# A change to a kernel

A Trainium2 kernel in raw Bass. Each change is traced through the code before it is run; then its result is given, and at the end why.

## The inputs

From the reference program:

~~~python
D_MODEL = 1024
BATCH = 1
SEQ = 512
DEPTH = 2
GRID_W = 64
CTX_LEN = 256
HEAD_DIM = 64
MIX_HALF = D_MODEL // 2
N_MOD = 9
D_FF = ((8 * D_MODEL // 3 + 127) // 128) * 128
EPS = 1e-6
ROPE_THETA = 10000.0
NEG = -1e30
N_EVEN = (DEPTH + 1) // 2
N_ODD = DEPTH // 2
A_HEADS = MIX_HALF // HEAD_DIM
A_KV_HEADS = A_HEADS // 4
WINDOW = 128
A_BLOCK = 128
A_W = A_HEADS * HEAD_DIM
A_KV = A_KV_HEADS * HEAD_DIM
B_GROUPS = MIX_HALF // HEAD_DIM
B_CHUNK = 128
B_W = B_GROUPS * HEAD_DIM
EVEN_SPLIT = [A_W, A_W + A_KV, A_W + 2 * A_KV, A_W + 2 * A_KV + B_W]
EVEN_IN = A_W + 2 * A_KV + 2 * B_W
EVEN_MIX = A_W + B_W
POOL_WINDOWS = (2, 4, 8, 16)
C_GROUPS = len(POOL_WINDOWS)
C_W = MIX_HALF
C_GROUP_W = C_W // C_GROUPS
D_HEADS = MIX_HALF // HEAD_DIM
D_W = D_HEADS * HEAD_DIM
NA_ROWS = 8
NA_COLS = 16
ODD_SPLIT = [C_W, C_W + D_W, C_W + 2 * D_W]
ODD_IN = C_W + 3 * D_W
ODD_MIX = C_W + D_W
DEPTH_2 = 1
HEAD_DIM_2 = 128
DN_HEADS = D_MODEL // 256
CONV_WIDTH = 4
CHUNK = 64
def setup_inputs(seed=0):
    out = dict(first_inputs(seed))
    for name, value in second_inputs(seed + 1).items():
        if name != "x":
            out[name + "_2"] = value
    return out
def setup_inputs(seed=0):
    import zlib
    import numpy as np
    out = dict(_drawn_inputs(seed))
    spreads = {}
    factors = {'ctx': 2.836,
     'a_q_gain': 8.0,
     'a_k_gain': 8.0,
     'a_sink': 8.0,
     'b_v_gain': 7.67,
     'b_bias': 3.44,
     'c_scale': 2.851,
     'd_q_gain': 8.0,
     'd_k_gain': 8.0,
     'd_rpb': 8.0,
     'norm_w_2': 5.685,
     'dn_dt_bias_2': 8.0,
     'dn_norm_w_2': 8.0,
     'q_norm_w_2': 8.0,
     'k_norm_w_2': 8.0}
    for name, (base, spread) in spreads.items():
        noise = np.random.default_rng([zlib.crc32(name.encode()), seed]).standard_normal(out[name].shape)
        drawn = base * np.exp(spread * noise) if base else spread * noise
        out[name] = jnp.asarray(drawn.astype(out[name].dtype))
    for name, factor in factors.items():
        out[name] = (out[name] * factor).astype(out[name].dtype)
    return out
~~~

## The kernel

This version passes the check below. Parts that the changes do not touch are left out, as marked.

~~~python
import concourse.bass as bass
from concourse import mybir
import math
import numpy as np
from contextlib import ExitStack
P = 128
D = 1024
KD = D // P
TX, TC = 512, 256
T = TX + TC
TZ = T + 2
ZROW = T + 64
# ... lines 13 to 18 left out
FORMED = (1, 2)
# ... lines 20 to 25 left out
UNITS = 7
# ... lines 27 to 55 left out
        self.n, self.stage, self.k = n, stage, k
# ... lines 57 to 64 left out
        self.first = k == 0 and stage.name.endswith("up0")
        self.made = (3, 4, 2) if k == 1 and stage.name.endswith("up0") else (0, 1, 2)
        self.order = (0, 1, 2, 3, 4, 6, 5) if self.first else tuple(range(UNITS))
def plan():
    stages = []
    for f in range(4):
        for i, (_, pairs) in enumerate(PARTS[f]):
            up = (pairs, KD, "formed") if f in FORMED else (2 * pairs, KD, "full+" if f < 3 else "x")
            stages += [Stage(f"ffn{f}_up{i}", *up),
                       Stage(f"ffn{f}_down{i}", KD, pairs, "full" if f < 3 else "own_x")]
        if f == 0:
            stages += [Stage("ev_qkv", 7, KD, "full+"), Stage("ev_uv", 8, KD, "full+"),
                       Stage("ev_out", 8, KD, "full")]
# ... lines 78 to 88 left out
def stream(stages):
# ... lines 90 to 96 left out
    def mods_beside(s, k):
# ... lines 98 to 101 left out
        formed = s.name[:4] in [f"ffn{f}" for f in FORMED]
# ... lines 103 to 115 left out
def build(nc, t):
    f32, f32r = mybir.dt.float32, mybir.dt.float32r
    ALU, ACT, AX = mybir.AluOpType, mybir.ActivationFunctionType, mybir.AxisListType
    STAGES = plan()
    ST = {s.name: s for s in STAGES}
    TILES, ADA, MODS = stream(STAGES)
    PROD, NTILES = TILES[ADA_START:], len(TILES)
    ctx = ExitStack()
    with ctx:
# ... lines 125 to 314 left out
        f_made, snapped, f_read, f_gate, f_silu = [S(x) for x in
            ("weight_forms_made", "products_copied", "products_read", "gates_scaled", "gates_silu")]
        n_sd, NORM_OF_FFN = S("norm_sd"), [0, 2, 3, 5]
        def done(n, step=None):
            tile = TILES[n]
            return tile.p + (tile.steps if step is None else tile.order.index(step) + 1)
        DR, SILU, last_in, slot, banks = {}, {}, {}, 1, {}
        DUOS = []
        READS, COPIES = [0], [0]
        for tile in PROD:
            if isinstance(tile, Pair):
                s = tile.s = len(DUOS)
                DUOS.append(tile)
# ... lines 328 to 359 left out
            if tile.stage.name == "od_out" and tile.k in (2, 3, 4):
                slot, first_slot = (2, slot) if tile.k == 2 else (3, first_slot) if tile.k == 3 else (1 - slot, None)
                if tile.k == 4:
                    slot = TILES[tile.n - 4].slot
# ... lines 364 to 389 left out
        class Load:
# ... lines 391 to 395 left out
            def raw(self, a=0, b=None):
                at = self.at % WMAX
                return raw[:, self.at // WMAX, at + a:at + (self.words if b is None else b)]
            def lo(self, a=0, b=None):
                at = self.at % WMAX
                return rawl[:, self.at // WMAX, at + a:at + (self.words if b is None else b)]
        def down_of_formed(stage):
            return stage.name[:4] in [f"ffn{f}" for f in FORMED] and "_down" in stage.name
# ... lines 404 to 430 left out
        SPLITS, OWN, SUMS_AT = {}, {}, {}
        for tile, a, b in zip(PROD, PROD[1:] + [None], PROD[2:] + [None, None]):
# ... lines 433 to 438 left out
            if tile.stage is ST["ffn2_down5"] and b.stage is ST["od_in_x"]:
                SPLITS[n] = [(b.n, 0), (b.n + 1, 0)] if b.k == 0 else []
            before = TILES[tile.stage.n[-1] + 1] if tile.stage.n[-1] + 1 < NTILES else None
            if isinstance(before, Pair):
                sums, units = ((6, {6: (0, 1), 7: (2, 3)}) if tile.stage is ST["ev_out"] else
                               (1, {1: (0, 1), 2: (2, 3)}) if before.first else (2, {4: (0, 1), 6: (2, 3)}))
                SPLITS[n] += [(before.n, i) for i in units.get(tile.k, ())]
                if tile.k == sums:
                    SUMS_AT[n] = before.s
# ... lines 448 to 450 left out
        for tile in PROD:
            if isinstance(tile, Pair):
                OWN[tile.n] = [4, 5, 6] if TILES[tile.n - 1].stage is not tile.stage else []
# ... lines 454 to 471 left out
        for n, beside in MODS.items():
            tile = TILES[n]
# ... lines 474 to 481 left out
        def acc(n, a, b):
            at = TILES[n].slot * TILES[n].stage.pitch + TILES[n].stage.origin
# ... lines 484 to 491 left out
        def load_tile(sp, n, src):
            tile = TILES[n]
# ... lines 494 to 521 left out
            eng.wait_ge(raw_loaded[load.half], load.landed)
        def unit_raw(n, i):
            tile = TILES[n]
            if i in (1, 2, 3):
                return made_w[:, tile.made[i - 1], :]
            load = tile.up if i in (4, 6) else tile.gate
            return load.raw(0, UNIT) if i in (0, 4) else load.raw(UNIT, WMAX)
        def unit_lo(n, i):
            tile = TILES[n]
            if i in (1, 2, 3):
                return made_l[:, tile.made[i - 1], :]
            load = tile.up if i in (4, 6) else tile.gate
            return load.lo(0, UNIT) if i in (0, 4) else load.lo(UNIT, WMAX)
        def hi_of(n, i=0):
            tile = TILES[n]
            count = UNIT if isinstance(tile, Pair) else tile.words
            return wh[:, HI_AT[n, i]:HI_AT[n, i] + count]
        def lo_of(n, i=0):
            return unit_lo(n, i) if isinstance(TILES[n], Pair) else TILES[n].load.lo()
        def split_hi(act, n, i=0):
            tile = TILES[n]
            if isinstance(tile, Pair):
                if i in (0, 5, 6):
                    landed(act, tile.up if i == 6 else tile.gate)
                else:
                    act.wait_ge(f_made, 4 * tile.s + {1: 1, 4: 2, 2: 3, 3: 4}[i])
                x = unit_raw(n, i)
            else:
                landed(act, tile.load)
                x = tile.load.raw()
            if HI_WAIT[n, i]:
                act.wait_ge(tile_done, HI_WAIT[n, i])
            nc.scalar.activation(hi_of(n, i), x, ACT.Copy).then_inc(w_hi, 1)
        def split_lo(dve, n, i=0):
            tile = TILES[n]
            dve.wait_ge(w_hi, SPLIT_NO[n, i])
            if isinstance(tile, Pair):
                dve.wait_ge(f_made, 4 * tile.s + (3 if i < 2 else 4))
                x = unit_raw(n, i)
            else:
                x = tile.load.raw()
            nc.vector.tensor_tensor(lo_of(n, i), x, hi_of(n, i), ALU.subtract).then_inc(w_lo, 1)
        def hi_beside(act, n):
            for m, i in SPLITS[n]:
                split_hi(act, m, i)
# ... lines 567 to 573 stand in the diff
                split_lo(dve, m, i)
        def chunk_products(stage, n, q, xh, xl):
            at = TILES[n].slot * stage.pitch
            hi, lo = hi_of(n), lo_of(n)
            segs = ((0, TC, TC), (TC, TX + 2, 512)) if TILES[n].unnormed else stage.segs
            for j, (w, x) in enumerate(((hi, xh), (hi, xl), (lo, xh))):
                for s, e, to in segs:
                    last = nc.tensor.matmul(
                        psum[:, at + to:at + to + e - s],
                        w[:, q * P:(q + 1) * P], x[:, q, s:e],
                        start=(q == 0 and j == 0), stop=(q == stage.chunks - 1 and j == 2))
            return last
        def weights_ready(pe, n):
            pe.wait_ge(w_lo, SPLIT_NO[n, 0])
            if TILES[n].free:
                pe.wait_ge(*TILES[n].free)
        def products(pe, stage, xh, xl, ready=None, side=None, then=None, own_ready=None, freed=None, first=0, early=None, end=None):
            if ready:
                first = 2
                pair = stage.n[0:2]
                for q in range(stage.chunks):
                    ready(q)
                    for n in pair:
                        if q == 0:
                            weights_ready(pe, n)
                        last = chunk_products(stage, n, q, xh, early if early is not None and q < NEARLY else xl)
                        if q == stage.chunks - 1:
                            last.then_inc(tile_done, 1)
                    if side:
                        side(q)
            own = first
            for k in range(first, end or stage.tiles):
                n = stage.n[k]
                weights_ready(pe, n)
                for q in range(stage.chunks):
                    if own_ready and k == own:
                        own_ready(q)
                    last = chunk_products(stage, n, q, xh, xl)
                    if freed and k == stage.tiles - 1 and q < stage.chunks - 1:
                        last.then_inc(freed, 1)
                last.then_inc(tile_done, 1)
                if then:
                    then(k)
        def act_tiles(act, stage, use=None):
            for k, n in enumerate(stage.n):
# ... lines 619 to 625 left out
        def drain_row(dve, stage, n, dst, lead=0):
# ... lines 627 to 637 left out
        def drain_to(dve, stage, dst, lead=0, norm=None, then=None):
            def use(n, k):
                if norm is not None and k == 0:
# ... lines 641 to 645 left out
        def residual(dve, stage, gate, n, k):
            dve.wait_ge(tile_done, done(n))
            for g, s, e, a in stage.parts:
                x, col = acc(n, a, a + e - s), gate(k, g)
                if col is None:
# ... lines 651 to 655 left out
        def drain_residual(dve, stage, gate, norm=None, split=None):
            def use(n, k):
                residual(dve, stage, gate, n, k)
                if k >= 1:
# ... lines 660 to 663 left out
                    if norm is not None:
# ... lines 665 to 674 left out
            if norm is not None:
# ... lines 676 to 753 left out
        def operand_lo(dve, k, c, scale, shifts=None):
            if (c % 4 == 0 if shifts is None else shifts) and k in NORM_SHIFT:
# ... lines 756 to 771 left out
            raw_form, scale = forms(c // 2)[0], norm_scale(k)
            first, second = (EVEN, ODD)[c % 2]
            act.wait_ge(mod_done, MOD_OF_NORM[k])
            nc.scalar.activation(raw_form[:, second, 0:HF], h[:, c, P:TX], ACT.Copy, scale=scale(c, 0))
            nc.scalar.activation(raw_form[:, first, TC:HF], h[:, c, 0:P], ACT.Copy, scale=scale(c, 0))
            nc.scalar.activation(raw_form[:, first, 0:TC], h[:, c, TX:T], ACT.Copy, scale=scale(c, 1)).then_inc(z_in, 1)
        def z_shifts(pool, k, c):
            layer, kind = NORM_SHIFT[k]
            raw_form = forms(c // 2)[0]
            first, second = (EVEN, ODD)[c % 2]
            nc.gpsimd.tensor_copy(raw_form[:, first, HF:FW], mod[:, layer, kind, c, :])
            nc.gpsimd.tensor_copy(raw_form[:, second, HF:FW], mod[:, layer, kind, c, :]).then_inc(z_shift, 1)
        def z_first(dve, k, m):
            x = forms(m)[0]
            dve.wait_ge(z_in, KD * FORM_NORMS[k] + 2 * m + 1)
            dve.wait_ge(z_shift, KD * FORM_NORMS[k] + 2 * m + 1)
            nc.vector.tensor_tensor(x[:, 6], x[:, 5], x[:, UNITS + 1], ALU.subtract).then_inc(z_made, 1)
        def z_sums(dve, k, m):
            x, base = forms(m)[0], 16 * FORM_NORMS[k]
            dve.wait_ge(z_in, KD * FORM_NORMS[k] + 2 * m + 2)
            dve.wait_ge(z_shift, KD * FORM_NORMS[k] + 2 * m + 2)
            nc.vector.tensor_tensor(x[:, 4], x[:, 3], x[:, UNITS + 1], ALU.subtract).then_inc(z_made, 1)
            dve.wait_ge(z_made, base + made_at(k, m, 1))
            nc.vector.scalar_tensor_tensor(x[:, 2], x[:, 6], -1.0, x[:, 3], ALU.mult, ALU.subtract).then_inc(z_made, 1)
            dve.wait_ge(z_made, base + made_at(k, m, 3))
            nc.vector.scalar_tensor_tensor(x[:, 1], x[:, 2], -1.0, x[:, 0], ALU.mult, ALU.subtract).then_inc(z_made, 1)
        def made_at(k, m, i):
            return 4 * m + i
        def z_hi(act, k, m):
            x, z = forms(m)
            act.wait_ge(z_made, 16 * FORM_NORMS[k] + made_at(k, m, 4))
            nc.scalar.activation(z[:, UNITS:2 * UNITS], x[:, 0:UNITS], ACT.Copy).then_inc(n_hi, 1)
        def z_lo(dve, k, m):
            x, z = forms(m)
            dve.wait_ge(z_made, 16 * FORM_NORMS[k] + made_at(k, m, 4))
            dve.wait_ge(n_hi, forms_at(k, m))
            nc.vector.tensor_tensor(z[:, 0:UNITS], x[:, 0:UNITS], z[:, UNITS:2 * UNITS], ALU.subtract).then_inc(n_z, 1)
        def z_group_hi(act, k, g):
            x, z = forms(3)
            a, b = GROUPS[g]
            act.wait_ge(z_made, 16 * FORM_NORMS[k] + made_at(k, 3, (1, 3, 4)[g]))
            nc.scalar.activation(z[:, UNITS + a:UNITS + b], x[:, a:b], ACT.Copy).then_inc(n_hi, 1)
        def z_group_lo(dve, k, g):
            x, z = forms(3)
            a, b = GROUPS[g]
# ... lines 817 to 823 stand in the diff
            f5, f6, f3 = [made_w[:, room, :] for room in pair.made]
            to, x, y, step, made = ((f5, u1, u2, 1, 0), (u1, u1, g1, None, 1), (f6, f5, g1, 2, 1), (f3, f6, g2, 3, 3))[i]
            before = [x.n for x in DUOS[:s] if step and x.made[step - 1] == pair.made[step - 1]]
            landed(dve, pair.up if i == 0 else pair.gate)
            if made:
# ... lines 829 to 835 stand in the diff
                operand_hi(act, k, c)
                square(act, k, c, stage.tokens)
            return use
        def squares_of(act, k, stage):
            def use(n, c):
                act.wait_ge(drained, DR[n])
                square(act, k, c, stage.tokens)
            return use
        def norm_sums(pe, k):
            if k == 0:
                pe.wait_ge(x_sq, 6)
                for a in range(T // P):
                    to = NPS[k] + zcol(a).start
                    last = nc.tensor.matmul(psum[:, to:to + P], ssx[:, a:a + 1].to_broadcast([P, P]), ident[:],
                                            start=True, stop=True)
                last.then_inc(n_sum, 1)
                return
            pe.wait_ge(n_add, KD * k)
            for g, s, e, a in norm_parts(k):
                for i in range(s, e, 256):
                    to = NPS[k] + a + i - s
                    last = nc.tensor.matmul(psum[:, to:to + 256], ones[:], scr[:, SQ_ALL, i:i + 256],
                                            start=True, stop=True)
            last.then_inc(n_sum, 1)
        def norm_first(k):
            return TC if NORM_TOKENS[k] == TX else 0
        def norm_logs(act, k):
            act.wait_ge(n_sum, k + 1)
            at = norm_first(k)
            nc.scalar.activation(rf[:, at:T], psum[:, NPS[k] + at:NPS[k] + T], ACT.Ln,
                                 bias=eps_c[:, 0:1], scale=1.0 / D).then_inc(n_sd, 1)
        def norm_roots(act, k):
            at = norm_first(k)
            act.wait_ge(n_sd, k + 1)
            nc.scalar.activation(rf[:, at:T], rf[:, at:T], ACT.Exp, scale=-0.5).then_inc(n_r, 1)
        def norm_factors(dve, k):
            dve.wait_ge(n_r, k + 1)
        SUMS_BEHIND = {0: 3, 1: 2, 2: 3, 3: 2, 4: 3, 5: 1, 6: 3}
        def beside_first(pe, k):
            return dict(ready=lambda q: pe.wait_ge(n_z, OPERAND_SPLITS[k] + q + 1),
                        side=lambda q: beside(pe, k, q))
        def beside(pe, k, q):
            if k == 0 and q == 0:
                ada_columns(pe, 2)
# ... lines 880 to 933 left out
        def ffn_parts(f):
            return [(ST[f"ffn{f}_up{i}"], ST[f"ffn{f}_down{i}"], f * NJ + at) for i, (at, _) in enumerate(PARTS[f])]
        def ffn_pe(pe, f):
            k = NORM_OF_FFN[f]
            for up, down, pairs in ffn_parts(f):
                if f in FORMED:
# ... lines 940 to 951 left out
        def formed_products(pe, up, norm):
            def step_of(n, step, ms):
                pair = TILES[n]
# ... lines 955 to 972 left out
            for n in up.n:
                if not TILES[n].first:
# ... lines 975 to 981 left out
                pe.wait_ge(*TILES[n].sums_free)
# ... lines 983 to 986 left out
        def formed_act(act, f, up, pairs):
            for k, n in enumerate(up.n):
                pair = TILES[n]
                s, jj = pair.s, pairs + k
                second = s and DUOS[s - 1].first
# ... lines 992 to 996 left out
                def copy(to, step, read, read_first, at=0):
                    other, last = DUOS[s + at], DUOS[s + at - 1] if s + at else None
# ... lines 999 to 1004 left out
                    norm_logs(act, NORM_OF_FFN[f])
                else:
                    for i in OWN[n]:
                        split_hi(act, n, i)
                if not second:
                    copy(s_a, 0, 3, 1)
                if pair.first:
                    norm_roots(act, NORM_OF_FFN[f])
                if not pair.first and not second:
                    copy(s_b, 1, 2, 4)
                paired = len(units) == UNITS
                if paired:
                    split(1)
                if not pair.first:
                    copy(s_u, 2, 1, 5)
                if paired:
                    split(2)
                act.wait_ge(f_gate, now + 1)
                nc.scalar.activation(fgate[:, 1, 0:HF], fgate[:, 1, 0:HF], ACT.Silu,
                                     bias=fgate[:, 1, HF:HF + 1]).then_inc(f_silu, 1)
                split(3)
                if pair.first:
                    copy(s_a, 0, 3, 1, 1)
                act.wait_ge(f_gate, now + 2)
                nc.scalar.activation(fgate[:, 0, 0:TC], fgate[:, 0, 0:TC], ACT.Silu, bias=fgate[:, 0, HF + 1:FW])
                nc.scalar.activation(fgate[:, 0, TC:HF], fgate[:, 0, TC:HF], ACT.Silu,
                                     bias=fgate[:, 0, HF:HF + 1]).then_inc(silu_done, 1)
                act.wait_ge(f_gate, now + 3)
                nc.scalar.activation(fhidh[:, k, HF:T], fup[:, 1, 0:HF], ACT.Copy).then_inc(f_silu, 1)
                split(1)
                if pair.first:
                    copy(s_b, 1, 2, 4, 1)
                act.wait_ge(f_read, READS[s + 1])
                nc.scalar.activation(fhidh[:, k, 0:HF], fup[:, 0, 0:HF], ACT.Copy).then_inc(hid_hi, 1)
                if f == FORMED[0] and k == 1 and pairs == f * NJ:
                    c_rows_act(act, 1)
        def formed_dve(dve, f, up, pairs):
            late = []
            for k, n in enumerate(up.n):
                pair = TILES[n]
                s, jj = pair.s, pairs + k
                bank = lambda step: psum[:, pair.banks[step] * 512:pair.banks[step] * 512 + FW]
                gate, val, r = fgate, fup, (rf[:, 0:HF], rf[:, HF:T])
                before = DUOS[s - 1] if s else pair
                paired = isinstance(TILES[n + 1], Pair)
# ... lines 1050 to 1056 stand in the diff
                    dve.wait_ge(tile_done, done(n, step))
                def add(to, a, b, count):
                    nc.vector.tensor_tensor(to, a, b, ALU.add).then_inc(f_read, 1)
                    dve.wait_ge(f_read, read0 + count)
                def hidden_lo(k, jj, half):
                    at = slice(half * HF, half * HF + HF)
                    if half:
                        dve.wait_ge(f_silu, 2 * s + 2)
                    else:
                        dve.wait_ge(hid_hi, jj + 1)
                    ins = nc.vector.tensor_tensor(fhidl[:, k, at], val[:, half, 0:HF], fhidh[:, k, at], ALU.subtract)
                    if not half:
                        ins.then_inc(hid_done, 1)
                if pair.first:
                    made(0, 1, 2)
                    norm_factors(dve, NORM_OF_FFN[f])
                    ready(2)
                    dve.wait_ge(snapped, COPIES[s] + 1)
                    add(s_u[:], s_a[:], bank(2), 1)
                    add(s_b[:], s_u[:], bank(1), 2)
                    split_lo(dve, *later[0])
                    ready(3)
                    add(gate[:, 1], s_b[:], bank(3), 3)
                else:
                    own = [4, 5, 6] if OWN[n] or before.first else [2, 3, 4, 5, 6]
                    for i in own[:2]:
                        split_lo(dve, n, i)
                    for k0, jj0 in late:
                        hidden_lo(k0, jj0, 0)
                    for i in own[2:]:
                        split_lo(dve, n, i)
                    made(0, 1, 2)
                    ready(3)
                    dve.wait_ge(snapped, COPIES[s] + 3)
                    add(gate[:, 1], bank(3), s_u[:], 1)
                nc.vector.tensor_tensor(gate[:, 1, 0:HF], gate[:, 1, 0:HF], r[1], ALU.mult).then_inc(f_gate, 1)
                made(3)
                if not pair.first:
                    split_lo(dve, *later[0])
                ready(4)
                if pair.first:
                    add(val[:, 1], bank(4), s_b[:], 4)
                    add(val[:, 0], bank(4), s_u[:], 5)
                else:
                    add(val[:, 1], bank(4), s_b[:], 2)
                link(dve, "dve", nc.vector.scalar_tensor_tensor(val[:, 1, 0:HF], val[:, 1, 0:HF], -1.0, r[1],
                                                                ALU.mult, ALU.mult))
                split_lo(dve, *later[1])
                ready(5)
                if pair.first:
                    nc.vector.tensor_copy(gate[:, 0, HF:FW], bank(5)[:, HF:FW])
                    nc.vector.tensor_tensor(gate[:, 0, 0:HF], bank(5)[:, 0:HF], r[0], ALU.mult).then_inc(f_gate, 1)
                    for i in (2, 3):
                        split_lo(dve, n + 1, i)
                else:
                    add(gate[:, 0], bank(5), s_a[:], 3)
                    nc.vector.tensor_tensor(gate[:, 0, 0:HF], gate[:, 0, 0:HF], r[0], ALU.mult).then_inc(f_gate, 1)
                dve.wait_ge(f_silu, 2 * s + 1)
                nc.vector.scalar_tensor_tensor(val[:, 1, 0:HF], val[:, 1, 0:HF], val[:, 1, HF:HF + 1],
                                               gate[:, 1, 0:HF], ALU.subtract, ALU.mult).then_inc(f_gate, 1)
                dve.wait_ge(f_gate, gate0 + 3)
                ready(6)
                if pair.first:
                    add(val[:, 0], bank(6), val[:, 0], 6)
                    up1, shift = val[:, 0, 0:HF], val[:, 0]
                else:
                    up1, shift = bank(6)[:, 0:HF], bank(6)
                link(dve, "dve", nc.vector.scalar_tensor_tensor(val[:, 0, 0:HF], up1, -1.0, r[0], ALU.mult, ALU.mult))
                hidden_lo(k, jj, 1)
                dve.wait_ge(silu_done, jj + 1)
                for part, col in ((slice(0, TC), HF + 1), (slice(TC, HF), HF)):
                    ins = nc.vector.scalar_tensor_tensor(val[:, 0, part], val[:, 0, part], shift[:, col:col + 1],
                                                         gate[:, 0, part], ALU.subtract, ALU.mult)
                ins.then_inc(f_read, 1)
                late = [(k, jj)]
                if not paired:
                    dve.wait_ge(f_read, READS[s + 1])
                    hidden_lo(k, jj, 0)
        def formed_pool(pool, f):
            k = NORM_OF_FFN[f]
            first = DUOS[(f - FORMED[0]) * NJ]
            pool.wait_ge(mod_done, MOD_OF_NORM[k])
            if f == FORMED[0]:
                pool.wait_ge(drained, DR[EO.n[0]])
            else:
# ... lines 1142 to 1149 stand in the diff
                    z_shifts(pool, k, c)
                pool.wait_ge(cb_in, queued(k, NQUEUED))
                c_rows(pool, 1)
        def form_act(act, k, stage):
            after = TILES[stage.n[-1] + 1].n
            in_place = not down_of_formed(stage)
            for c, n in enumerate(stage.n):
                hi_beside(act, n)
                if c in (3, 5, 7):
                    z_hi(act, k, c // 2 - 1)
                if c == KD - 1:
                    if in_place:
                        act.wait_ge(tile_done, done(n))
                        z_forms(act, k, KD - 2)
                    else:
                        z_group_hi(act, k, 0)
                    for i in OWN[after]:
                        split_hi(act, after, i)
                act.wait_ge(drained, DR[n])
                if not (in_place and c == KD - 2):
                    z_forms(act, k, c)
                square_apart(act, k, c)
            for g in range(0 if in_place else 1, 3):
                z_group_hi(act, k, g)
        def form_dve(dve, k, stage, gate):
            after = TILES[stage.n[-1] + 1].n
            in_place = not down_of_formed(stage)
            for c, n in enumerate(stage.n):
                if c in (2, 4, 6):
                    z_first(dve, k, c // 2 - 1)
                    z_sums(dve, k, c // 2 - 1)
                if c == KD - 1 and not in_place:
                    z_first(dve, k, 3)
                if in_place and c in (0, KD - 1):
                    lo_beside(dve, n)
                    residual(dve, stage, gate, n, c)
                else:
                    residual(dve, stage, gate, n, c)
                    lo_beside(dve, n)
                if c in (3, 5, 7):
                    z_lo(dve, k, c // 2 - 1)
            for i in OWN[after]:
                split_lo(dve, after, i)
            if in_place:
                z_first(dve, k, 3)
            z_sums(dve, k, 3)
            last_square(dve, k)
            for g in range(3):
                z_group_lo(dve, k, g)
        NORMED_IN_TILE = (range(0, 4), range(0, 0), range(4, 8), range(0, 0))
        def ffn_act(act, f):
            k, layer, s = NORM_OF_FFN[f], f // 2, 2 * (f % 2)
            for up, down, pairs in ffn_parts(f):
                def silu(n, j):
# ... lines 1204 to 1206 left out
                    if f == 3 and TILES[n].unnormed:
# ... lines 1208 to 1212 left out
                    if f == 3 and TILES[n].unnormed:
# ... lines 1214 to 1225 left out
                if f in FORMED:
# ... lines 1227 to 1229 left out
                if down is ffn_parts(f)[-1][1] and AFTER_FFN[f] in FORM_NORMS:
                    form_act(act, AFTER_FFN[f], down)
                    continue
                act_tiles(act, down, next_operand(act, AFTER_FFN[f], down) if down is ffn_parts(f)[-1][1] else None)
        def ffn_dve(dve, f):
            k, layer, s = NORM_OF_FFN[f], f // 2, 2 * (f % 2)
            tok = ffn_parts(f)[0][0].tokens
            for up, down, pairs in ffn_parts(f):
                def hidden(n, j):
                    jj, b = j // 2, j // 2 % 2
                    p, gate = scr[:, 2 + b, 0:tok], scr[:, b, 0:tok]
                    if f == 3 and TILES[n].unnormed:
# ... lines 1242 to 1279 left out
                if f in FORMED:
# ... lines 1281 to 1284 left out
                last = down is ffn_parts(f)[-1][1]
# ... lines 1286 to 1664 left out
        EQ, EU, EO = ST["ev_qkv"], ST["ev_uv"], ST["ev_out"]
# ... lines 1666 to 1700 left out
            pool.dma_start(ev_mask[:], t["c_ev_mask"]).then_inc(ev_mask_in, 16)
            for i, u in enumerate(EUNITS):
                if i < 4:
                    pool.wait_ge(eq_hi, EQ_HI)
                else:
                    pool.wait_ge(at_pc, i - 3)
                nc.gpsimd.tensor_tensor(u.place[u.beside], u.query, u.place[u.r], ALU.subtract).then_inc(zq_lo, 1)
        class EvenUnit:
            def __init__(self, u, hd, n):
                self.u, self.hd, self.n = u, hd, n
                r = self.r = slice(hd % 2 * 64, hd % 2 * 64 + 64)
                self.beside = slice(64 - r.start, 128 - r.start)
                g, s = hd // 4, slice(n * P, (n + 1) * P)
                self.place = zq[:, hd % 2 * 2 + n % 2, :]
                lo, hi = (max(n - 1, 0), min(n + 1, 3)) if n < 4 else (0, -1)
                self.local = (hi - lo + 1) * P
                self.keys = [((kh[:, g, TX:T], kl[:, g, TX:T]), 256, 256)]
                if self.local:
                    near = slice(lo * P, (hi + 1) * P)
                    self.keys.append(((kh[:, g, near], kl[:, g, near]), 512, self.local))
                self.own_s = 1024 if u < SECOND_S or u % 2 else 0
                self.masks, self.mask_pe = None, []
                if u >= SECOND_S:
                    self.mask_pe = [(512, 0)] * (0 < n < 4) + [(512 + (n > 0) * P + P, P)] * (n < 3)
                elif n in (1, 2):
                    self.masks = (self.scores(512, 3 * P).rearrange("p (a k) -> p a k", a=3)[:, 0:3:2, :],
                                  ev_mask[:].rearrange("p (a k) -> p a k", a=2))
                elif n < 4:
                    self.masks = (self.scores(512 + (n == 0) * P, P), ev_mask[:, (n == 0) * P:(n == 0) * P + P])
                tiles = [4, 5] + list(range(lo, hi + 1))
                self.vals = [vdup[:, x, g, hd % 2, :] for x in tiles]
                self.c0, self.w, self.k = 256, len(tiles) * P, u % 4
                self.factor = 12 + 12 * (hd // 2) + 2 * n + hd % 2
                self.query, self.pair_out = ev[r, QROW + hd // 2, s], ev[:, QROW + hd // 2, s]
            def scores(self, c, w):
                return psum[:, self.own_s + c:self.own_s + c + w]
            def probs(self):
                return ev_s[:, self.u % 2, 0:self.w]
        SECOND_S = 32
        EUNITS = [EvenUnit(12 * m + 2 * n + j, 2 * m + j, n) for m in range(4) for n in range(6) for j in range(2)]
        NE = total["u"] = len(EUNITS)
        EV_TURNS = 5
        def at(first, later):
            return {(5 * k - 5 + later if k else first): k for k in range(8)}
# ... lines 1745 to 1751 stand in the diff
        CAT_STEPS = {31: 0, 33: 1, 39: 2, 42: 3, 44: 4, 47: 5, 48: 6}
        def chunks_at(i):
            return (1, 2, 1, 2, 2)[(i - 1) % 5] if i else 2
        def item_sums(pe, row, at, pick, sem, sq):
            for a in range(6):
                c = E_SUM + at + a * pick.shape[-1]
                last = token_sums(c, sq[:, a * P:(a + 1) * P], pick)
            last.then_inc(sem, 1)
        def qk_sums(pe, i):
            pe.wait_ge(e_sq, i + 1)
            if i:
                pe.wait_ge(e_root, i)
            if i < 2:
                item_sums(pe, KROW + i, 6 * i, sel64[:, 18:19], e_sum, esq[:, i % 2])
            else:
                item_sums(pe, QROW + i - 2, 12 * i - 12, sel64[:, 18:20], e_sum, esq[:, i % 2])
        def vv_sums(pe, m):
            pe.wait_ge(v_sq, m + 1)
            if m == 0:
                pe.wait_ge(e_root, 6)
            item_sums(pe, VVROW + m, 64 + 12 * m, sel64[:, 18:20], v_sum, esq[:, m % 2])
        def qk_square(act, i):
            row = KROW + i if i < 2 else QROW + i - 2
            act.wait_ge(drained, DR[EQ.n[row]])
            if i >= 2:
                act.wait_ge(e_sum, i - 1)
            nc.scalar.activation(esq[:, i % 2], ev[:, row, :], ACT.Square).then_inc(e_sq, 1)
        def qk_root(act, i):
            act.wait_ge(e_sum, i + 1)
            if i < 2:
                nc.scalar.activation(er[:, 6 * i:6 * i + 6], psum[:, E_SUM + 6 * i:E_SUM + 6 * i + 6], ACT.Sqrt,
                                     bias=eps_c[:, 0:1], scale=1.0 / 64).then_inc(e_root, 1)
            else:
                c = 12 * i - 12
                nc.scalar.activation(er[:, c:c + 12], psum[:, E_SUM + c:E_SUM + c + 12], ACT.Sqrt,
                                     bias=eps_c[:, 2:3], scale=1.0).then_inc(e_root, 1)
        def qk_factor(dve, i):
            dve.wait_ge(e_root, i + 1)
            if i < 2:
                nc.vector.reciprocal(er[:, 6 * i:6 * i + 6], er[:, 6 * i:6 * i + 6]).then_inc(e_r, 1)
            else:
                c = 12 * i - 12
                link(dve, "dve", nc.vector.reciprocal(er[:, c:c + 12], er[:, c:c + 12]))
                nc.vector.tensor_scalar(er[:, 48 + c:60 + c], er[:, c:c + 12], -1.0, None, ALU.mult).then_inc(e_r, 1)
# ... lines 1796 to 1837 left out
        def chunks_pe(pe, run, count):
            for s, k, q in run.take(count, True):
                n = s.n[k]
                if q == 0:
                    weights_ready(pe, n)
                last = chunk_products(s, n, q, zh, zl)
                if q == s.chunks - 1:
                    last.then_inc(tile_done, 1)
        def beside_act(act, run, i, count):
            row = lambda k: ev[:, VVROW + k, :]
            if i in DRAIN:
                k = DRAIN[i]
# ... lines 1850 to 1875 left out
        def beside_dve(dve, run, i, count):
            row = lambda k: ev[:, VVROW + k, :]
            if i in DRAIN:
                k = DRAIN[i]
# ... lines 1880 to 1949 left out
        def even_pe(pe):
# ... lines 1951 to 1962 left out
            for turn in range(EV_TURNS):
# ... lines 1964 to 1982 left out
                chunks_pe(pe, run, 3)
# ... lines 1984 to 1988 left out
                u = EUNITS[i]
                pe.wait_ge(zq_lo, i + 1)
                if u.hd == 4:
                    pe.wait_ge(ek_lo, EK_LO + 2)
                if i == SECOND_S:
                    pe.wait_ge(drained, all_drained(EU))
                elif i:
                    pe.wait_ge(at_e, i if i < SECOND_S else i - 1)
                for (k_hi, k_lo), c, w in u.keys:
                    masks = u.mask_pe if c == 512 else []
                    nc.tensor.matmul(u.scores(c, w), u.place, k_hi, start=True, stop=False)
                    last = nc.tensor.matmul(u.scores(c, w), u.place, k_lo, start=False, stop=not masks)
                    for at, m in masks:
                        last = nc.tensor.matmul(u.scores(at, P), ident[:], ev_mask[:, m:m + P], start=False,
                                                stop=(at, m) == masks[-1])
                last.then_inc(at_qk, 1)
            def transposes(i):
                u = EUNITS[i]
                if i < SECOND_S:
                    pe.wait_ge(at_p, i + 1)
                else:
                    pe.wait_ge(at_e, i + 1)
                if i >= 1:
                    pe.wait_ge(at_pc, i)
                for j in range(len(u.vals)):
                    last = nc.tensor.transpose(psum[:, E_PT + j * P:E_PT + (j + 1) * P],
                                               u.probs()[:, j * P:(j + 1) * P], ident[:])
                last.then_inc(at_t, 1)
            def values(i):
                pair = EUNITS[i:i + 2]
                pe.wait_ge(at_pc, i + 2)
                if i >= 2:
                    pe.wait_ge(at_o, i)
                tiles = len(pair[0].vals)
                for j in range(tiles):
                    for u in pair:
                        last = nc.tensor.matmul(psum[u.r, E_OUT:E_OUT + P], u.vals[j],
                                                ev_pt[:, u.u % 2, j * P:(j + 1) * P],
                                                start=j == 0, stop=j == tiles - 1)
                if i >= SECOND_S:
                    pe.wait_ge(at_p, i + 2)
                    for u in pair:
                        last = nc.tensor.matmul(psum[u.r, E_INV:E_INV + P], rinv[:, u.k:u.k + 1].to_broadcast([P, 64]),
                                                ident[:], start=True, stop=True)
# ... lines 2033 to 2045 stand in the diff
            for i in range(SECOND_S + 1, NE + 2):
                if i + 1 < NE:
                    score(i + 1)
                if i % 2:
                    values(i - 3)
                if i <= NE:
                    transposes(i - 1)
                if i in MIX_STEPS:
                    mix_pe(pe, MIX_STEPS[i])
            def chunk_there(q):
                pe.wait_ge(ev_cat_lo, CAT_CHUNKS.index(q) + 1)
            products(pe, EO, zh, zl, ready=chunk_there)
        def even_act(act):
            def along(n, k):
                if k == 0:
                    norm_logs(act, 1)
                    norm_roots(act, 1)
                if k in (3, 4, 6):
                    qk_root(act, {3: 0, 4: 1, 6: 2}[k])
                if k != 2:
                    qk_square(act, k if k < 2 else k - 1)
            act_tiles(act, EQ, along)
            run = Along(EU)
            def query_hi(i):
                u = EUNITS[i]
                return nc.scalar.activation(u.place[u.r], u.query, ACT.Copy)
            for turn in range(EV_TURNS):
                if turn < 3:
                    qk_root(act, turn + 3)
                beside_act(act, run, turn - EV_TURNS, 3)
                if turn in (2, 3):
                    act.wait_ge(e_rope, turn)
                    nc.scalar.activation(kh[:, turn - 2, :], ev[:, KROW + turn - 2, :], ACT.Copy).then_inc(ek_hi, 1)
                if turn == 3:
                    for i in range(4):
                        last = query_hi(i)
                    last.then_inc(eq_hi, 1)
            for i in range(NE + 2):
                if i < NE:
                    u = EUNITS[i]
                    act.wait_ge(at_s, i + 1)
                    nc.scalar.activation(u.probs(), u.scores(u.c0, u.w), ACT.Exp, bias=nmx[:, u.k:u.k + 1],
                                         scale=er[:, u.factor:u.factor + 1],
                                         accum_out=rsum[:, u.k:u.k + 1]).then_inc(at_e, 1)
                    nc.scalar.activation(esink[:, u.k:u.k + 1], cols[:, SINK + u.hd:SINK + u.hd + 1], ACT.Exp,
# ... lines 2091 to 2105 left out
                beside_act(act, run, i, chunks_at(i))
# ... lines 2107 to 2110 left out
        def even_dve(dve):
# ... lines 2112 to 2171 left out
            for i in range(NE + 2):
# ... lines 2173 to 2182 left out
                if i - 1 in VV_STEPS:
                    vv_rows_dve(dve, VV_STEPS[i - 1])
                if i - 1 in MIX_STEPS:
                    mix_dve(dve, MIX_STEPS[i - 1])
                beside_dve(dve, run, i, chunks_at(i - 1) if i else 0)
# ... lines 2188 to 2193 left out
        OX, OKV0, OKV, OO = ST["od_in_x"], ST["od_in_kv0"], ST["od_in_kv"], ST["od_out"]
# ... lines 2195 to 2402 left out
        def odd_pe(pe):
# ... lines 2404 to 2424 left out
            for turn, count in enumerate(OD_BEFORE):
# ... lines 2426 to 2431 left out
                chunks_pe(pe, run, count)
# ... lines 2433 to 2681 left out
        DI, DZ, GD = ST["dn_in"], ST["dn_z"], ST["gates_dn"]
        SW = [ST[f"swa{hd}_in"] for hd in range(4)]
        BD, SZ, GS, BS, OU = ST["br_dn"], ST["swa_z"], ST["gates_swa"], ST["br_swa"], ST["out"]
# ... lines 2685 to 2696 left out
        def along_pe(pe, run, count, then=None):
            for s, k, q in run.take(count):
# ... lines 2699 to 2701 left out
                xh, xl = (odnh, odnl) if s is BD else (zh, zl)
# ... lines 2703 to 2755 left out
        def dn_pool(pool):
            pool.wait_ge(drained, all_drained(ST["ffn3_down2"]))
# ... lines 2758 to 3368 left out
        def swa_dve(dve):
            def drain(s, k):
                n = s.n[k]
                if s is BD:
# ... lines 3373 to 3376 left out
                elif s is SZ:
# ... lines 3378 to 3496 left out
        def _(sp):
            start_sp(sp)
            sources = {"ev_qkv": t["ev_in"], "ev_out": t["ev_out"], "od_out": t["od_out"],
                       "dn_in": t["w2_dn"], "dn_z": t["w2_z"], "swa_z": t["w2_sz"], "gates_dn": t["w2_ga"],
                       "br_dn": t["w2_bd"], "br_swa": t["w2_bs"], "out": t["w2_out"]}
            def source(tile, half=0):
                name, k = tile.stage.name, tile.k
                if name.startswith("ffn"):
                    f, i = int(name[3]), int(name[-1])
                    if f in FORMED and "_up" in name:
# ... lines 3507 to 3523 left out
        def _(pool):
            start_pool(pool)
            even_pool(pool)
            for f in FORMED:
# ... lines 3528 to 3576 left out
        for first in heads:
# ... lines 3578 to 3626 left out
def lay_out(inp):
# ... lines 3628 to 3632 left out
    first = [0, 2, 1, 3]
# ... lines 3634 to 3641 left out
    for i in FORMED:
# ... lines 3643 to 3650 left out
    a["ev_out"] = tiles(np.concatenate([f["ev_w_out"][0][512:], f["ev_w_out"][0][:512]]), KD)
# ... lines 3652 to 3701 left out
~~~

## The check

Each version is built for the chip and then run in the instruction-level simulator with its race detector on. The run must end, and the outputs must be finite and agree with the reference within bounds. A version can fail by a data race, a semaphore race, a deadlock, NaN or inf, wrong values, a read of memory that it has not written, or a refusal by the build. The simulator fills memory that was never written with NaN and refuses most reads of bytes that still belong to an earlier tile.

## Change 1, to the kernel above

~~~diff
--- before.py
+++ after.py
@@ -567,7 +567,7 @@
         def lo_beside(dve, n):
             for j in MODS[n]:
                 mod_rows(dve, j)
-            if n in SUMS_AT:
+            if n in SUMS_AT and TILES[n].stage is ST["ev_out"] or n in SUMS_AT and not DUOS[SUMS_AT[n]].first:
                 for i in range(4):
                     weight_sum(dve, SUMS_AT[n], i)
             for m, i in SPLITS[n]:
@@ -817,7 +817,11 @@
             dve.wait_ge(z_made, 16 * FORM_NORMS[k] + made_at(k, 3, 4))
             dve.wait_ge(n_hi, forms_at(k, 3, g))
             nc.vector.tensor_tensor(z[:, a:b], x[:, a:b], z[:, UNITS + a:UNITS + b], ALU.subtract).then_inc(n_z, 1)
-        def weight_sum(dve, s, i):
+        def weight_sums(pool, s):
+            for i in range(4):
+                pool.wait_ge(f_made, 4 * s + i)
+                weight_sum(pool, s, i, nc.gpsimd)
+        def weight_sum(dve, s, i, engine=nc.vector):
             pair = DUOS[s]
             g1, g2 = pair.gate.raw(0, UNIT), pair.gate.raw(UNIT, WMAX)
             u1, u2 = pair.up.raw(0, UNIT), pair.up.raw(UNIT, WMAX)
@@ -829,7 +833,7 @@
                 dve.wait_ge(f_made, 4 * s + made)
             if before:
                 dve.wait_ge(tile_done, done(before[-1], step))
-            nc.vector.tensor_tensor(to, x, y, ALU.add).then_inc(f_made, 1)
+            engine.tensor_tensor(to, x, y, ALU.add).then_inc(f_made, 1)
         def next_operand(act, k, stage):
             def use(n, c):
                 act.wait_ge(drained, DR[n])
@@ -1050,7 +1054,7 @@
                 later = [x for x in SPLITS[n] if not (paired and x[1] >= 2)]
                 read0, gate0 = READS[s], 3 * s
                 def made(*which):
-                    if paired:
+                    if paired and not pair.first:
                         for i in which:
                             weight_sum(dve, s + 1, i)
                 def ready(step):
@@ -1142,8 +1146,11 @@
                 pool.wait_ge(tile_done, done(first.n - KD - 1))
             for c in range(KD - 2 if f == FORMED[0] else KD):
                 z_shifts(pool, k, c)
+            if f != FORMED[0]:
+                weight_sums(pool, first.s)
             for c in range(1, NQUEUED + 1):
                 queue_square(pool, k, c)
+            weight_sums(pool, first.s + 1)
             if f == FORMED[0]:
                 pool.wait_ge(tile_done, done(EO.n[-1]))
                 for c in range(KD - 2, KD):
@@ -1745,7 +1752,7 @@
         DRAIN, CUBE, TANH, GELU = at(-3, 0), at(-2, 1), at(-2, 2), at(-1, 3)
         VV_SQUARE, VV_GAIN, VV_SUM = [{i: k for i, k in x.items() if k < 4} for x in (at(-1, 3), at(0, 4), at(1, 5))]
         VV_ROOT = 15
-        VV_STEPS = {16 + a: a for a in range(6)}
+        VV_STEPS = {17 + a: a for a in range(6)}
         MIX_STEPS = {34 + s: s for s in range(12)}
         CAT_ROWS = [QROW, QROW + 1, QROW + 2, UROW, UROW + 1, UROW + 2, UROW + 3, QROW + 3]
         CAT_CHUNKS = [4, 5, 6, 0, 1, 2, 3, 7]
@@ -2033,13 +2040,16 @@
                 last.then_inc(at_pv, 2)
             for i in range(SECOND_S + 1):
                 score(i)
-                chunks_pe(pe, run, chunks_at(i))
+                if i not in DRAIN:
+                    chunks_pe(pe, run, chunks_at(i))
                 if i in VV_SUM:
                     vv_sums(pe, VV_SUM[i])
                 if i >= 3 and i % 2:
                     values(i - 3)
                 if i >= 1:
                     transposes(i - 1)
+                if i in DRAIN:
+                    chunks_pe(pe, run, chunks_at(i))
                 if i in VV_STEPS:
                     vv_rows_pe(pe, VV_STEPS[i])
             score(SECOND_S + 1)
~~~

### Trace

1. The diff, hunk by hunk.
- `lo_beside`: DVE makes `SUMS_AT` sums only beside `ev_out`, or when the pair is not `first`. Touches `f_made`, `made_w`, raw weights.
- `weight_sums` is new: Pool runs `weight_sum` for i = 0..3, each behind `pool.wait_ge(f_made, 4 * s + i)`; `weight_sum` gains an `engine`.
- The increment of `f_made` now goes on that engine's `tensor_tensor`.
- `made(...)` in `formed_dve` does nothing for a `first` pair.
- `formed_pool`: sums of `first.s` (second formed FFN only) after the shifts; sums of `first.s + 1` after `queue_square`, for both.
- `VV_STEPS` moves from 16..21 to 17..22.
- `even_pe`: on steps in `DRAIN`, `chunks_pe` goes after `vv_sums`, `values` and `transposes`.

2. First question: is each pair still summed exactly once? Pair s=0 is summed by DVE beside `ev_out` (first clause true), and Pool skips it because of `if f != FORMED[0]`. Pair s=1 was `made(0, 1, 2)` and `made(3)` in the first pair's pass and is now Pool's. Pair 2 is made by DVE in pair 1's pass when `paired`. The first pair of `ffn2_up0` is dropped by `lo_beside` and taken by Pool. Later stages' k=0 pairs are not `first` (the name must end in `up0`) and stay with DVE. Each is covered once.

3. Do two engines incrementing `f_made` race? Pool's i=0 for s=1 waits for 4, so DVE's four increments for s=0 are complete. DVE's next sum is for s=2, where i=0 has `made` = 0 and no `f_made` wait of its own. Before it, in pair 1's pass, DVE runs `split_lo(dve, n, i)` for units such as 4 and 5, each with `dve.wait_ge(f_made, 4 * tile.s + 4)`, which is 8. Those lines order Pool's 5..8 before DVE's 9. For the second formed FFN, `wait_ge(f_made, 4 * s)` again puts Pool behind DVE. The counts stay ordered.

4. Is the Pool operation legal? It is a `tensor_tensor` add whose operands are raw weight words and `made_w`, filled by weight loads and sums rather than in PSUM; a DMA cannot write PSUM. The Trainium skill's GPSIMD page gives Pool elementwise two-input ops on SBUF, only slower. Each later sum depends on an earlier one, and the skill warns that Pool instructions do not order the Q7 cores; each core keeps its own partitions here, and `f_made` waits stand between them anyway.

5. What does each sum wait for besides `f_made`? The entries are `((f5, u1, u2, 1, 0), (u1, u1, g1, None, 1), (f6, f5, g1, 2, 1), (f3, f6, g2, 3, 3))`. A room used before is guarded by
`before = [x.n for x in DUOS[:s] if step and x.made[step - 1] == pair.made[step - 1]]` and
`if before: dve.wait_ge(tile_done, done(before[-1], step))`.
Run for s=1, i.e. k=1 of `ffn1_up0`: `made` is (3, 4, 2), while pair 0 has (0, 1, 2).
- i=0, step 1: room 3 against 0, no wait.
- i=1: step None, no wait.
- i=2, step 2: room 4 against 1, no wait.
- i=3, step 3: `made[2]` is 2 in both, so `before` = [pair 0], and Pool waits for `done(pair0.n, 3)`.
Pair 0's order is (0, 1, 2, 3, 4, 6, 5), so `order.index(3) + 1` is 4: the wait is for `tile_done` at pair 0's `p` + 4, the end of its fourth product step.

6. Where does that wait stand in Pool's program for `FORMED[0]`? The order is now: `z_shifts` for c = 0..5 (`range(KD - 2 ...)`), the `queue_square` calls, `weight_sums(pool, first.s + 1)`, then `pool.wait_ge(tile_done, done(EO.n[-1]))` and `z_shifts` for c = 6 and 7. Pool's queue is in order, so shifts 6 and 7 cannot be issued until i=3 of pair 1 passes its wait.

7. Can pair 0's step 3 complete without shifts 6 and 7? Shifts c = 6, 7 belong to `forms(3)`. DVE's `z_first(dve, k, 3)` has `dve.wait_ge(z_shift, KD * FORM_NORMS[k] + 2 * 3 + 1)`, seven increments beyond this norm's base. Each `z_shifts` call adds one, so six calls leave it at base + 6, one short. `z_sums(dve, k, 3)` needs base + 8.
Without `z_first`, `z_made` does not reach `made_at(k, 3, 1)`. `z_group_hi` waits for `made_at(k, 3, (1, 3, 4)[g])`, so even g=0 is stuck, and `z_group_lo` waits on `made_at(k, 3, 4)`. Hence no operand of block 3 exists.
The body of `formed_products` is left out. Still, `step_of(n, step, ms)` takes blocks `ms`, and D = 1024 is covered by chunk pairs m = 0..3. DVE adds `bank(2)` and `bank(3)` after `ready(step)` as whole products, so a completed step contains block 3.

8. Could another path break the loop? `z_shift` is incremented in the printed code only by `z_shifts`, and the two missing calls stand behind the wait. DVE sits in program order: `form_dve` ends with `z_first(dve, k, 3)`, `z_sums`, `z_group_lo`, all before `formed_dve`. `tile_done` is a cumulative count in product order, so later tiles cannot supply it ahead of pair 0. The old code met the same room-2 wait on DVE in `made(3)`, placed after `ready(3)` and with Pool already past its shifts; the dependency was harmless there. The cycle is: Pool (i=3 wait) → PE step 3 of pair 0 → `z_group_lo`/`z_group_hi` of block 3 → `z_first(3)` → `z_shift` 7 → Pool.

9. Does the second formed FFN have the same trouble? There `z_shifts` runs for all KD values before `weight_sums(pool, first.s)`, so step 3 of its first pair can finish. `split_hi` at tile 1 of the down stage waits on Pool's sums, and Pool waits on `mod_done` first; ACT's own `act.wait_ge(mod_done, MOD_OF_NORM[k])` for c=0 stands earlier, so that wait adds no new cycle.

10. The `even_pe` hunk: `DRAIN` keys are -3, 0, 5, ..., 30. At i=5 the chunks now follow `values(2)` and `transposes(4)`. The run's tile order is unchanged. Whether DVE or ACT could wait on the moved chunk before `at_p` or `at_pc` turns on lines of `even_dve` and `even_act` that are left out, so nothing is claimed. `VV_STEPS` moves for PE and DVE through one dictionary.

11. Weighing: the `f_made` ordering and engine legality hold. The riskiest item is the position of `weight_sums(pool, first.s + 1)` ahead of the last two shifts for `FORMED[0]`. The room-2 wait makes a closed cycle on every schedule, independent of timing. The forecast is that the run stops in the first formed FFN with Pool, PE and DVE waiting on each other.

Verdict before the run: it deadlocks (chance of passing: 4 in 100).

### Result

The version deadlocked.

~~~text
DeadlockException: Deadlock detected!
simulate(): machine quiescent with 54 timeline(s) still parked — deadlock:
  core 0 I-1567: parked on SemWait { wait: SyncWait { sync_type: semaphore, id: 110, ant_name: Some("tile_done"), wait_mode: sem_ge_imm, wait_value: Some(111), wait_reg: None }, receive_overhead_ns: 35 }
  core 0 I-20300: parked on SemWait { wait: SyncWait { sync_type: semaphore, id: 125, ant_name: Some("norm_added"), wait_mode: sem_ge_imm, wait_value: Some(16), wait_reg: None }, receive_overhead_ns: 29 }
[cut]
~~~

## Trying a fix

Steps 5 to 8 found this cycle. The `tile_done` 111 wait is likely Pool's fourth sum; `norm_added` 16 is `KD * 2` in `norm_sums`, likely starved behind DVE's `z_first(dve, k, 3)`. The message is cut. Shifts 6 and 7 must precede the sums; the second formed FFN already complies.

~~~diff
--- before.py
+++ after.py
@@ -1151,9 +1151,10 @@
             for c in range(1, NQUEUED + 1):
                 queue_square(pool, k, c)
-            weight_sums(pool, first.s + 1)
             if f == FORMED[0]:
                 pool.wait_ge(tile_done, done(EO.n[-1]))
                 for c in range(KD - 2, KD):
                     z_shifts(pool, k, c)
+            weight_sums(pool, first.s + 1)
+            if f == FORMED[0]:
                 pool.wait_ge(cb_in, queued(k, NQUEUED))
                 c_rows(pool, 1)
~~~

All eight shifts now precede the room-2 wait, so block 3 and pair 0's step 3 can finish. DVE's first split of pair 1 needs only three sums, and none of those waits on step 3. `c_rows` stays behind the sums; its printed ACT counterpart follows pair 1. Left-out waits in `c_rows` or in the loads, and a second fault in the later formed FFN, remain the risks, but a pass is more likely than not. Chance of passing: 77 in 100.

The patched version passed the check.

The pass confirms that no further fault stood behind the cycle for this check; the patched version was not run on a chip. The patch cures the fault and keeps the room-2 wait. The first try's "must precede the sums" is too wide: only the fourth sum (i=3) has that wait. Moving that sum alone behind the shifts should also break the cycle, but that version was not run. The try inferred the owner of the `tile_done` wait, and the body of `c_rows` and the waits in the loads are in lines left out.

## Why change 1 failed

The deciding rule is from the code: a wait in an engine's program holds back the increments after it. Before the change the room-2 wait stood in DVE's program, after block 3 had been formed, and Pool's shifts had no sum in front of them.

A chip would hang too: the cycle consists of semaphore waits that none of the stalled engines can satisfy. No chip run was made.

The trace in hindsight. The forecast was right. Steps 5 to 7 decided it, and they hold. The message adds an edge that step 8 left out: `last_square` stands between `z_sums` and `z_group_lo`, so PE also likely stops in `norm_sums`. Step 7 rested partly on the left-out body of `formed_products`; the `norm_added` wait supports its conclusion that PE cannot go on. Step 10 left the moved `chunks_pe` open, and step 9 found no new cycle in the second formed FFN; the patched version keeps both changes and passes the simulator, which settles them for the check only.

To carry over. When work moves to another engine's queue, list every wait it carries, including slot-reuse waits, and check that none depends on increments which that queue issues later.
